# A change to a kernel

A Trainium2 kernel in Tile. Each change is traced through the code before it is run; then its result is given, and at the end why.

## The inputs

From the reference program:

~~~python
D_MODEL = 1024
BATCH = 1
SEQ = 256
DEPTH = 1
GRID_W = 64
CTX_LEN = 256
D_FOURIER = 512
F_GROUPS = 4
F_GROUP_DIM = D_FOURIER // F_GROUPS
D_RNN = 1024
RNN_HEADS = 8
RNN_BLOCK = D_RNN // RNN_HEADS
CONV_W = 4
CONV_LEFT = 2
LRU_C = 8.0
COL_R0 = D_FOURIER
COL_G0 = COL_R0 + D_RNN
COL_M0 = COL_G0 + D_RNN
D_IN = COL_M0 + 2 * D_MODEL
N_EXPERTS = 32
TOP_K = 4
D_EXPERT = 1024
SWIGLU_ALPHA = 1.702
SWIGLU_LIMIT = 7.0
MOE_BLOCK = 256
EPS = 1e-6
kernel_name = "hybrid_fnet_rglru_moe_dit_block"
_drawn_inputs = setup_inputs
def setup_inputs(seed: int = 0) -> dict:
    key = jax.random.key(seed)
    ks = jax.random.split(key, 32)
    f32 = jnp.float32
    nrm = lambda k, s, sc: jax.random.normal(k, s, f32) * sc
    u = jax.random.uniform(ks[16], (DEPTH, 2, D_RNN), f32, 0.9, 0.999)
    a0 = u ** (1.0 / LRU_C)
    lru_lambda = jnp.log(a0) - jnp.log1p(-a0)
    return {
        "x": nrm(ks[0], (BATCH, SEQ, D_MODEL), 1.0),
        "c": nrm(ks[1], (BATCH, D_MODEL), 1.0),
        "ctx": nrm(ks[2], (BATCH, CTX_LEN, D_MODEL), 1.0),
        "c_ctx": nrm(ks[3], (D_MODEL,), 1.0),
        "w_ada": nrm(ks[4], (DEPTH, D_MODEL, 6 * D_MODEL), 0.5 * D_MODEL ** -0.5),
        "b_ada": nrm(ks[5], (DEPTH, 6 * D_MODEL), 0.01),
        "norm1": 1.0 + nrm(ks[6], (DEPTH, D_MODEL), 0.02),
        "w_in": nrm(ks[7], (DEPTH, D_MODEL, D_IN), D_MODEL ** -0.5),
        "conv_w": nrm(ks[8], (DEPTH, CONV_W, D_RNN), CONV_W ** -0.5),
        "conv_b": nrm(ks[9], (DEPTH, D_RNN), 0.01),
        "gate_a_w": nrm(ks[10], (DEPTH, 2, RNN_HEADS, RNN_BLOCK, RNN_BLOCK), RNN_BLOCK ** -0.5),
        "gate_a_b": nrm(ks[11], (DEPTH, 2, D_RNN), 0.01),
        "gate_x_w": nrm(ks[12], (DEPTH, 2, RNN_HEADS, RNN_BLOCK, RNN_BLOCK), RNN_BLOCK ** -0.5),
        "gate_x_b": nrm(ks[13], (DEPTH, 2, D_RNN), 0.01),
        "lru_lambda": lru_lambda,
        "w_fourier": nrm(ks[14], (DEPTH, D_FOURIER, D_MODEL), D_FOURIER ** -0.5),
        "w_rnn": nrm(ks[15], (DEPTH, D_RNN, D_MODEL), D_RNN ** -0.5),
        "w_out": nrm(ks[17], (DEPTH, D_MODEL, D_MODEL), D_MODEL ** -0.5),
        "norm2": 1.0 + nrm(ks[18], (DEPTH, D_MODEL), 0.02),
        "w_router": nrm(ks[19], (DEPTH, D_MODEL, N_EXPERTS), D_MODEL ** -0.5),
        "b_router": nrm(ks[20], (DEPTH, N_EXPERTS), 0.01),
        "w_gu": nrm(ks[21], (DEPTH, N_EXPERTS, D_MODEL, 2 * D_EXPERT), D_MODEL ** -0.5),
        "b_gu": nrm(ks[22], (DEPTH, N_EXPERTS, 2 * D_EXPERT), 0.01),
        "w_down": nrm(ks[23], (DEPTH, N_EXPERTS, D_EXPERT, D_MODEL), D_EXPERT ** -0.5),
        "b_down": nrm(ks[24], (DEPTH, N_EXPERTS, D_MODEL), 0.01),
        "norm_f": 1.0 + nrm(ks[25], (D_MODEL,), 0.02),
    }
def setup_inputs(seed=0):
    import zlib
    import numpy as np
    out = dict(_drawn_inputs(seed))
    spreads = {}
    factors = {'norm1': 5.685,
     'conv_b': 3.313,
     'gate_a_b': 42.756,
     'gate_x_b': 33.135,
     'norm2': 13.02,
     'b_router': 31.158,
     'b_gu': 46.303,
     'b_down': 193.925,
     'norm_f': 22.294}
    for name, (base, spread) in spreads.items():
        noise = np.random.default_rng([zlib.crc32(name.encode()), seed]).standard_normal(out[name].shape)
        drawn = base * np.exp(spread * noise) if base else spread * noise
        out[name] = __import__('jax').numpy.asarray(drawn.astype(out[name].dtype))
    for name, factor in factors.items():
        out[name] = (out[name] * factor).astype(out[name].dtype)
    return out
~~~

## The kernel

This version passes the check below. Parts that the changes do not touch are left out, as marked.

~~~python
import math
from contextlib import ExitStack
import numpy as np
import concourse.bass as bass
import concourse.tile as tile
from concourse import mybir
from concourse._compat import with_exitstack
import concourse._compat as _compat
def _quiet(msg, *args, **kwargs):
    pass
_compat.warn_once_per_call_stack = _quiet
_compat.log.warn_once_per_call_stack = _quiet
F32 = mybir.dt.float32
F32R = mybir.dt.float32r
BF = mybir.dt.bfloat16
I32 = mybir.dt.int32
U32 = mybir.dt.uint32
AF = mybir.ActivationFunctionType
OP = mybir.AluOpType
AX = mybir.AxisListType
ET = mybir.EngineType
P = 128
T = 256
D = 1024
KD = D // P
DF = 512
NE = 32
TOPK = 4
FE = 1024
CAP = 64
SUB = 32
BOTH = 3 * SUB
EPS = 1e-6
ALPHA = 1.702
LIMIT = 7.0
SLOT = 2048
NSLOT = 19
NT2K = 8
CW = 256
LAST = NE
FIRST = 2
BIG = 3e38
LA = 4
WIDTH = 10
LAG = 0.0
ROOM = 3.59
SLACK = 1.55
SPARE = 0
ORDER = "a g0 a R1 a g1 four0 a a M0 four1 R2 g2 G3 G2 g3 a M4 G1 a R3 a g4 M1 g5 G0 M6 a M5 a f0 M2 a g6 g7 M7 M3 a f1 f2 r0 a f3 r1 a a r2 r3 o0 o1 a o2 o3"
KEEP = "179751691773701935118751"
BIAS = 8
HEAD = "ada0 R0 ada1 ada2 ada3 F0 ada4 F1 ada5 ada6 ada7"
STEPS = "p0 s0 l0 R0 p1 n0 s1 l1 p2 s2 l2 F0 p3 mR01 s3 mR02 l3 p4 mF02 F1 s4 mR03 mF03 l4 p5 mR04 s5 p6 mF14 l5 s6 p7 mF05 l6 mF15 s7 mR06 mF06 l7 mF07 mF17 mR07"
SPLIT = {"R0": "APVP", "F0": "VPVP", "F1": "APVP"}
WARM = 10
HEAD_END = 62.0
STEP = {"R": 5.85, "F": 2.95, "g": 2.85, "G": 2.95, "M": 2.95, "f": 2.95, "r": 2.95, "o": 2.95, "four": 2.0, "ada": 1.05}
def order_of(text):
    n = 0
    for w in text.split():
        if w == "a":
            yield "ada", n
            n += 1
        else:
            yield w.rstrip("0123456789"), int(w[-1])
S_C, S_CC, S_N1, S_N2, S_CW, S_CB, S_GA, S_GX, S_LAM, S_END = 0, 8, 16, 24, 32, 64, 72, 88, 104, 120
C_ID, C_UT, C_IO, C_END = 0, 128, 256, 512
B_CH, B_END = 512, 768
N_C = T // 2 + 1
@with_exitstack
def block_kernel(ctx: ExitStack, tc: tile.TileContext, x, cx, small, b_ada, w_ada0, w_ada, w_in, gate_w,
                 w_f, w_r, w_o, w_rt, b_rt, w_gu, b_gu, w_dn, b_dn, nf, c_a, c_b, out):
    nc = tc.nc
    V, S, G, PE = nc.vector, nc.scalar, nc.gpsimd, nc.tensor
    per = ctx.enter_context(tc.tile_pool(name="per", bufs=1))
    tmp = ctx.enter_context(tc.tile_pool(name="tmp", bufs=1))
    rng = ctx.enter_context(tc.tile_pool(name="rng", bufs=NSLOT))
    psp = ctx.enter_context(tc.tile_pool(name="psp", bufs=8, space=bass.MemoryType.PSUM))
    ctx.enter_context(tc.manual_schedule())
    def bank():
        return psp.tile([P, 512], F32, name="bank")
    def t2k(dt=F32):
        return tmp.tile([P, 512], dt, name="t2k", bufs=NT2K)
    def extra(name, shape=(P, 8 * 67)):
        return tmp.tile(list(shape), F32, name=name)
    def square_sum(src, acc):
        junk = tmp.tile([P, src.shape[-1]], BF, name="t2k", bufs=NT2K)
        S.activation(junk, src, AF.Square, accum_out=acc)
    now = [0.0]
    tf = {"A": 0.0, "V": 0.0, "P": 0.0, "D": 0.0}
    at = {}
    def book(e, cost, after=0.0):
        tf[e] = max(tf[e], now[0], after) + cost
        return tf[e]
    def least(after=0.0, **cost):
        return min(cost, key=lambda e: max(tf[e], now[0], after) + cost[e])
    free = [NSLOT]
    held = {}
    todo = []
    def slot(name, dt=F32):
        assert free[0] > 0, name
        free[0] -= 1
        t = rng.tile([P, SLOT], dt, name="slot")
        held[name] = t
        return t
    def drop(*names):
        for name in names:
            del held[name]
            free[0] += 1
    def load(name, src, a):
        t = slot(name)
        if a == 0:
            nc.sync.dma_start(out=t[:src.shape[0], :src.shape[1]], in_=src)
        else:
            nc.sync.dma_start(out=t.rearrange("p (a f) -> p a f", a=a) if a > 1 else t, in_=src)
        at[name] = book("D", 2.6, now[0] + 1.5) + 2.0
    def pump(keep=0):
        while todo and free[0] > keep:
            load(*todo.pop(0))
    def get(name, a):
        while name not in held:
            load(*todo.pop(0))
        return held[name].rearrange("p (a f) -> p a f", a=a)
# ... lines 124 to 155 left out
    sm = t2k()[:S_END, :P]
    nc.sync.dma_start(out=sm, in_=small)
    ca = per.tile([P, C_END], F32, name="ca")
    nc.sync.dma_start(out=ca, in_=c_a)
    ident = ca[:, C_ID:C_ID + P]
    before = ca[:, C_UT:C_UT + P]
    iota1 = ca[:, C_IO:C_IO + T]
    xs = per.tile([P, 2, D], F32, name="xs")
    hc = slot("hc").rearrange("p (t d) -> p t d", t=2)
    hx = slot("hx").rearrange("p (t d) -> p t d", t=2)
    for a, src in ((xs, x), (hc, cx)):
        for t in range(2):
            nc.sync.dma_start(out=a[:, t], in_=src[t * P:(t + 1) * P])
    b0 = t2k()[:2 * KD, :P]
    nc.sync.dma_start(out=b0, in_=b_ada[0:4].rearrange("a (b f) -> (a b) f", f=P))
    tf["D"] = 8.0
    pump(10)
    def ada_bias(g):
        b4 = t2k()[:4]
        nc.sync.dma_start(out=b4, in_=b_ada[4 * g:4 * g + 4])
        return b4
    def hilo(hi, lo, src, n, after=0.0):
        ca, cv = 0.2 + 0.00083 * n, 0.05 + 0.00074 * n
        if least(after, A=ca, V=cv) == "A":
# ... lines 180 to 185 left out
        if least(t, V=cv, P=cp + LAG) == "V":
# ... lines 187 to 190 left out
    def mm3(p, l, r, start, stop):
        PE.matmul(p, lhsT=l[0], rhs=r[0], start=start, stop=False, skip_group_check=True)
        PE.matmul(p, lhsT=l[0], rhs=r[1], start=False, stop=False, skip_group_check=True)
        PE.matmul(p, lhsT=l[1], rhs=r[0], start=False, stop=stop, skip_group_check=True)
    pt = bank()
    PE.transpose(pt[:, :S_END], sm, ident[:S_END, :S_END])
    smT = per.tile([P, S_END], F32, name="smT")
    V.tensor_copy(smT, pt[:, :S_END])
    sg = tmp.tile([P, 16], F32, name="sg")
    S.activation(sg, smT[:, S_C:S_C + 16], AF.Sigmoid)
    sil = tmp.tile([P, KD, 32], F32, name="ct")
# ... lines 202 to 204 left out
    def rstd_of(ss, n):
        v = tmp.tile([P, 4, 4], F32, name="rs", bufs=3)[:, :, :n]
        V.tensor_scalar(v[:, 0], ss, 0.25 / D, 0.25 * EPS, op0=OP.mult, op1=OP.add)
        S.activation(v[:, 1], v[:, 0], AF.Sqrt)
        V.reciprocal(v[:, 2], v[:, 1])
        for t in range(n):
            V.scalar_tensor_tensor(v[:, 3, t:t + 1], v[:, 2, t:t + 1], v[:, 0, t:t + 1], v[:, 1, t:t + 1],
                                   op0=OP.mult, op1=OP.add)
        V.reciprocal(v[:, 3], v[:, 3])
        return v[:, 3]
    lam = smT[:, S_LAM:S_END]
    sp = per.tile([P, 2, 16], F32, name="sp")
    lw = tmp.tile([P, 4, 16], F32, name="lw")
    def decay():
        G.tensor_scalar(lw[:, 0], lam, -1.0, None, op0=OP.mult)
        V.tensor_tensor(lw[:, 1], lam, lw[:, 0], op=OP.min)
        S.activation(lw[:, 1], lw[:, 1], AF.Exp)
        G.tensor_scalar(lw[:, 2], lw[:, 1], 2.0, None, op0=OP.add)
        V.reciprocal(lw[:, 2], lw[:, 2])
        G.tensor_mul(lw[:, 1], lw[:, 1], lw[:, 2])
        G.tensor_mul(lw[:, 2], lw[:, 1], lw[:, 1])
        G.tensor_scalar(lw[:, 3], lw[:, 2], 1.0 / 19, 1.0 / 17, op0=OP.mult, op1=OP.add)
        for j in (15, 13, 11, 9, 7, 5, 3, 1):
            G.tensor_mul(lw[:, 3], lw[:, 3], lw[:, 2])
            G.tensor_scalar(lw[:, 3], lw[:, 3], 1.0 / j, None, op0=OP.add)
        G.tensor_mul(lw[:, 3], lw[:, 3], lw[:, 1])
        G.tensor_scalar(lw[:, 3], lw[:, 3], 16.0, None, op0=OP.mult)
        G.tensor_scalar(lw[:, 0], lw[:, 0], 0.0, 8.0, op0=OP.max, op1=OP.mult)
        G.tensor_add(sp[:, 1], lw[:, 3], lw[:, 0])
        G.tensor_scalar(sp[:, 0], sp[:, 1], 0.5, None, op0=OP.mult)
        G.tensor_scalar(sp[:, 1], sp[:, 1], -1.0, None, op0=OP.mult)
    decay()
    ss = tmp.tile([P, 4], F32, name="ss", bufs=2)
    S.activation(sg[:, 0:1], sg[:, 0:1], AF.Sqrt)
    for i, src in enumerate((xs[:, 0], xs[:, 1], hc[:, 0], hc[:, 1])):
        if i % 2:
            V.scalar_tensor_tensor(hx[:, 1], src, 1.0, src, op0=OP.mult, op1=OP.mult, accum_out=ss[:, i:i + 1])
# ... lines 242 to 244 left out
    def normed(o):
        for t in range(2):
            S.activation(hx[:, t, o], xs[:, t, o], AF.Copy, scale=rs[:, t:t + 1])
        for t in range(2):
            V.tensor_scalar(hc[:, t, o], hc[:, t, o], rs[:, 2 + t:3 + t], None, op0=OP.mult)
    normed(slice(0, 2 * P))
    def ada_step(p, n, k):
        w = get(f"ada{n}", 4)
        for j in range(4):
            PE.matmul(p[32 * j:32 * j + 32], lhsT=sil[:, k, :], rhs=w[:, j], start=k == 0, stop=False,
                      skip_group_check=True)
        drop(f"ada{n}")
    def ada_end(p, b4, m):
        for j in range(4):
            PE.matmul(p[32 * j:32 * j + 32], lhsT=ident[0:4, j:j + 1].to_broadcast([4, 32]), rhs=b4,
                      start=False, stop=True, skip_group_check=True)
        S.activation(m, p, AF.Copy)
        return m
    def ada_cols(m):
        p = bank()
        for c in range(4):
            PE.transpose(p[:, c * P:(c + 1) * P], m[:, c * P:(c + 1) * P], ident)
        return p.rearrange("p (c v j r) -> p c v j r", c=4, v=2, j=2)
    def ada_row(m, j, dst, scale=1.0):
        p = bank()
        PE.matmul(p, lhsT=ident[:, 32 * j:32 * j + 1].to_broadcast([P, P]), rhs=m, start=True, stop=True)
        S.activation(dst, p, AF.Copy, scale=scale)
    sp_of, bk_of = {}, {}
    def split_half(it, j):
# ... lines 274 to 279 left out
        else:
            raw, key, last = get(f"{n}{c}", KD)[:, 4 * j:4 * j + 4], f"{n}{c}", j
        t = slot(f"{n}{c}s{j}", F32R).rearrange("p (s k f) -> p s k f", s=2, k=4)
        at[it, j] = hilo(t[:, 0], t[:, 1], raw, D, at.get(key, 0.0))
        if n == "f":
# ... lines 285 to 288 left out
    def hparts(k, i, o=0, n=T):
        return [h[:, k, o:o + n] for h in hT[i]]
    def pe_R(c, ks):
        if ks[0] == 0:
            bk_of["R", c] = [bank(), bank()]
        for k in ks:
            t = sp_of[("R", c), k // 4]
            for i in range(2):
                for a in range(2):
                    mm3(bk_of["R", c][i][:, a * T:(a + 1) * T], [t[:, s, k % 4, i * P:(i + 1) * P] for s in range(2)],
                        hparts(k, a), k == 0 and a == 0, k == KD - 1)
    def pe_w(it, j, acts):
        if j == 0:
            bk_of[it] = bank()
        t = sp_of[it, j]
        for k in range(4 * j, 4 * j + 4):
            for i in range(2):
                mm3(bk_of[it][:, i * T:(i + 1) * T], [t[:, s, k % 4, i * P:(i + 1) * P] for s in range(2)], acts(k),
                    k == 0 and i == 0, k == KD - 1)
    def pe_t(it, ks, acts):
        if ks[0] == 0:
            bk_of[it] = bank()
        for k in ks:
            t = sp_of[it, k // 4]
            for i in range(2):
                mm3(bk_of[it][:, i * T:(i + 1) * T], acts(k, i), [t[:, s, k % 4] for s in range(2)],
                    k == 0 and i == 0, k == KD - 1)
    def pe_f(it, j):
        if j == 0:
            bk_of[it] = bank()
        t = sp_of[it, 0]
        for g in range(4):
            mm3(bk_of[it][:, j * T:(j + 1) * T], [t[:, s, g, j * P:(j + 1) * P] for s in range(2)],
                [yTs[:, s, g] for s in range(2)], g == 0 and j == 0, g == 3)
    def two(p):
        return p.rearrange("p (a t) -> p a t", a=2)
    Z, U, A, L, GP, PG = {}, {}, {}, {}, {}, {}
    yl = None
    def tap(j, h):
        return smT[:, S_CW + j * KD + h:S_CW + j * KD + h + 1]
    def conv_z(c):
        ub = per.tile([P, 2, 512], F32, name="row")
        for i in range(2):
            h, p = 2 * c + i, bk_of["R", c][i]
            z = Z[h] = extra(f"b{h % 4}").rearrange("p (r l) -> p r l", r=8)
            U[h] = ub[:, i]
            S.activation(z[:, :, 2:66], p.rearrange("p (r l) -> p r l", r=8), AF.Copy)
# ... lines 336 to 342 left out
    def conv_u(h):
        e = V
        at["u", h] = book("V", 3.8, at["z", h])
        z, u = Z.pop(h), U[h]
        e.tensor_copy(z[:, 1:4, 0:2], z[:, 0:3, 64:66])
        e.tensor_copy(z[:, 0:3, 66:67], z[:, 1:4, 2:3])
        uu = u.rearrange("p (r l) -> p r l", r=8)
        e.tensor_scalar(uu, z[:, :, 0:64], tap(0, h), smT[:, S_CB + h:S_CB + h + 1], op0=OP.mult, op1=OP.add)
        for j in (1, 2, 3):
            e.scalar_tensor_tensor(uu, z[:, :, j:j + 64], tap(j, h), uu, op0=OP.mult, op1=OP.add)
    def gate_split(h):
        gw, us = [t2k(F32R), t2k(F32R)], [t2k(F32R), t2k(F32R)]
        key = f"gates{h // 4}"
        t = hilo(gw[0], gw[1], get(key, 4)[:, h % 4], 512, at[key])
        if h % 4 == 3:
            drop(key)
        at[("g", h), 0] = max(t, hilo(us[0], us[1], U[h], 512, at["u", h]))
        GP[h] = gw, us
    def pe_gates(h):
        gw, us = GP.pop(h)
        PG[h] = []
        for d in range(2):
            for i in range(2):
                p = bank()
                o = (2 * i + d) * P
                mm3(p, [g[:, o:o + P] for g in gw], us, True, True)
                PG[h].append(p)
    def lru_gates(h):
        if h % 2 == 0:
            L["a"] = slot(f"La{h}").rearrange("p (h d t) -> p h d t", h=2, d=2)
        A[h] = L["a"][:, h % 2]
        l = L[h] = slot(f"L{h}").rearrange("p (a d t) -> p a d t", a=2, d=2)
        for d in range(2):
            for i, s0 in ((0, S_GA), (1, S_GX)):
                c = s0 + d * KD + h
                S.activation(l[:, i, d], PG[h][2 * d + i], AF.Sigmoid, bias=smT[:, c:c + 1])
                t = book("A", 0.7 if d or i else 2.0)
            at["t", h] = book("P", 1.55, t)
            G.tensor_mul(l[:, 1, d], l[:, 1, d], U[h])
    def lru_decay(h):
        l = L[h]
        for d in range(2):
            c = d * KD + h
            S.activation(A[h][:, d], l[:, 0, d], AF.Exp, scale=sp[:, 1, c:c + 1])
            S.activation(l[:, 0, d], l[:, 0, d], AF.Tanh, scale=sp[:, 0, c:c + 1])
            at["d", h] = book("A", 1.45 if d or h % 2 else 2.7)
            V.scalar_tensor_tensor(l[:, 1, d], A[h][:, d], 1.0, l[:, 1, d], op0=OP.add, op1=OP.mult)
            at["b", h, d] = book("V", 1.06, at["d", h])
    def lru_sqrt(c):
        for h in (2 * c, 2 * c + 1):
            S.activation(L[h][:, 0], L[h][:, 0], AF.Sqrt)
            at["s", h] = book("A", 1.05 if h % 2 else 2.35)
    def lru_scan(h, d):
        l = L[h]
        V.tensor_mul(l[:, 0, d], l[:, 0, d], l[:, 1, d])
        a, b, y = A[h][:, d], l[:, 0, d], l[:, 1, d]
        if d == 0:
            V.tensor_tensor_scan(y, a, b, 0.0, op0=OP.mult, op1=OP.add)
        else:
            V.tensor_tensor_scan(y[:, T - 1::-1], a[:, T - 1::-1], b[:, T - 1::-1], 0.0, op0=OP.mult, op1=OP.add)
            V.tensor_tensor_scan(y[:, 2 * T - 1:T - 1:-1], a[:, 2 * T - 1:T - 1:-1], b[:, 2 * T - 1:T - 1:-1],
                                 y[:, 0:1], op0=OP.mult, op1=OP.add)
        at["sc", h, d] = book("V", 2.75 if d else 3.55, max(at["s", h], at["b", h, d]))
    def lru_out(h):
        nonlocal yl
        l = L[h]
        if yl is None:
            yl = slot("yl").rearrange("p (k t) -> p k t", k=KD)
        e, n, cost = (V, "V", 0.42) if least(V=0.42, P=1.1) == "V" else (G, "P", 1.1)
        at["y", h] = book(n, cost, at["sc", h, 1])
        e.tensor_add(yl[:, h], l[:, 1, 0, T:], l[:, 1, 1, T:])
        drop(f"L{h}")
        if h % 2:
            drop(f"La{h - 1}")
    az = []
    def fourier(i):
        nonlocal yTs
        if i == 0:
            for g in range(4):
# ... lines 422 to 432 left out
            return
        yTs = slot("yT", F32R).rearrange("p (s g t) -> p s g t", s=2, g=4)
        for g in range(4):
            if g % 2 == 0:
# ... lines 437 to 450 left out
        drop("ft")
    gl, yTs, ysp, ms = None, None, [], []
    mg, there = {}, set()
    def merge_slot(i):
        if i not in mg:
            mg[i] = slot(f"mg{i}").rearrange("p (k t) -> p k t", k=KD)
        return mg[i]
    n_gl = 0
    ft = zf = None
    units, pending = [], []
    def add(level, needs, engines, f, *args):
        units.append((level, len(at) + len(units), needs, engines, f, args))
        units.sort(key=lambda u: u[0])
    def slots_of(f):
        return 2 if f is ys_part and not ysp else 1 if f is lru_out and yl is None else 0
    def run_unit(force=False):
        for u in units:
            if all(k in at and (force or at[k] <= now[0] + SLACK) for k in u[2]) \
                    and (force or min(tf[e] for e in u[3]) < now[0] + ROOM and free[0] >= slots_of(u[4])):
                units.remove(u)
                u[4](*u[5])
                return True
        return False
    ada_p, ada_b = {}, {}
    g1b = None
    mod2 = per.tile([P, 2, KD], F32, name="mod2")
    wrt = tmp.tile([P, KD, NE], F32, name="gw")
    ss2 = tmp.tile([P, 2, 4], F32, name="ss2")
    pl = []
    def tokens(k, t):
        return hparts(k, 1, t * P, P)
    def x_half(k):
        return hparts(k, 1)
    def pre(it, j):
        n, c = it
        if n == "g":
            gate_split(c)
        elif n in w_of or n == "f":
            split_half(it, j)
    def mid(it, j):
# ... lines 491 to 497 left out
        elif n in "GM":
# ... lines 499 to 509 left out
        elif n == "ada":
# ... lines 511 to 515 left out
            if k == KD - 1:
                m = per.tile([P, 512], F32, name="m2") if g == 2 else t2k()
                ada_b[g] = ada_end(ada_p[g], ada_b[g], m)
                done_ada[g] = True
        if n == "f":
            if j:
                drop(f"f{c}s0")
        elif n in w_of:
            drop(f"{n}{c}s{j}")
    def ys_part(q):
        nonlocal ysp
        if not ysp:
            ysp = [slot(f"ys{s}", F32R).rearrange("p (k t) -> p k t", k=KD) for s in range(2)]
        o = slice(4 * q, 4 * q + 4)
        e, n, cost = (V, "V", 1.2) if least(V=1.2, P=2.3) == "V" else (G, "P", 2.3)
        e.tensor_mul(gl[:, o], gl[:, o], yl[:, o])
        at["ys", q] = hilo(ysp[0][:, o], ysp[1][:, o], gl[:, o], D, book(n, cost))
        if q:
            drop("gl", "yl")
    def post(it, j):
        nonlocal gl, ms, g1b, n_gl
        n, c = it
        banks[0] -= {"R": 2, "g": 4}.get(n, 1) * (j == 1 or n == "g") if n not in ("ada", "four") else n == "ada" and c % 8 == 7
# ... lines 539 to 545 left out
        elif n == "G" and j:
            if gl is None:
                gl = slot("gl").rearrange("p (k t) -> p k t", k=KD)
            V.tensor_copy(gl[:, 2 * c:2 * c + 2], two(bk_of[it]))
            book("V", 0.7)
# ... lines 551 to 592 left out
        elif n == "r" and j:
            if not ms:
                ms = [slot(f"ms{s}", F32R).rearrange("p (k t) -> p k t", k=KD) for s in range(2)]
            o = slice(2 * c, 2 * c + 2)
            V.scalar_tensor_tensor(mg[1][:, o], mg[1][:, o], 1.0, two(bk_of[it]), op0=OP.add, op1=OP.mult)
# ... lines 598 to 621 left out
    ones = per.tile([P, P], F32, name="ones")
    V.memset(ones, 1.0)
    lb = per.tile([P, NE], F32, name="lb")
    bt = per.tile([3 * NE, 2 * FE], BF, name="bt")
    sel = per.tile([3 * NE, NE], BF, name="sel")
    brt = per.tile([1, NE], F32, name="brt")
    iota0 = per.tile([P, NE], F32, name="iota0")
    V.tensor_scalar(iota0, iota1[:, :NE], -1.0, None, op0=OP.add)
    def bias_load():
        raw = slot("bias")
        at["bias"] = book("D", 2.5) + 2.0
        for g in range(3):
            nc.sync.dma_start(out=raw[g * NE:(g + 1) * NE], in_=b_gu)
        V.tensor_add(sel, ident[:3 * NE, :NE], ident[:3 * NE, NE:2 * NE])
        V.tensor_add(sel, sel, ident[:3 * NE, 2 * NE:3 * NE])
# ... lines 637 to 649 left out
    def router_tables():
        p = bank()
        for k in range(KD):
            PE.matmul(p[:, :NE], lhsT=mod2[:, 0, k:k + 1].to_broadcast([P, P]), rhs=wrt[:, k, :],
                      start=k == 0, stop=False)
        PE.matmul(p[:, :NE], lhsT=ones[0:1, :], rhs=brt, start=False, stop=True)
        V.tensor_copy(lb, p[:, :NE])
        V.tensor_mul(wrt, wrt, mod2[:, 1].unsqueeze(2).to_broadcast([P, KD, NE]))
    def residual(c, p):
        s = slice(c * CW, (c + 1) * CW)
        q = t2k()
        for t in range(2):
            V.tensor_mul(q[:, t * T:(t + 1) * T], p[:, t], g1b[c // 2][:, (c % 2) * CW:(c % 2 + 1) * CW])
            V.tensor_add(xs[:, t, s], xs[:, t, s], q[:, t * T:(t + 1) * T])
            square_sum(xs[:, t, s], ss2[:, t, c:c + 1])
    lq = {}
    def logits_t(c, engines="V"):
        q = lq[c] = t2k()
        n = 2 * T // len(engines)
        pT = [bank()[:, :n] for _ in engines]
        for i in range(4):
            t, o = i // 2, i * P
            PE.transpose(pT[o // n][:, o % n:o % n + P], xs[:, t, (2 * c + i % 2) * P:(2 * c + i % 2 + 1) * P], ident)
        for i, e in enumerate(engines):
            if e == "A":
                S.activation(q[:, i * n:(i + 1) * n], pT[i], AF.Copy)
            else:
                V.tensor_copy(q[:, i * n:(i + 1) * n], pT[i])
    def logits(c):
        if not pl:
            pl.extend([bank(), bank()])
        q = lq.pop(c)
        for t in range(2):
            for i in range(2):
                k = 2 * c + i
                PE.matmul(pl[t][:, :NE], lhsT=q[:, (2 * t + i) * P:(2 * t + i + 1) * P], rhs=wrt[:, k, :],
                          start=k == 0, stop=k == KD - 1)
    def small_tiles():
        return 4 * len(GP) + len(az) + 2 * (g1b is not None) + any(g not in (0, 2) and not done_ada[g] for g in ada_p)
    def may_pre(it):
        return it[0] != "g" or at.get(("u", it[1]), 1e9) <= now[0] + 1.0 and small_tiles() + 4 < NT2K
    done_ada = {1: False, 2: False}
    banks = [0]
    def banks_of(s):
        (n, c), j = s
        return {"R": 2, "g": 4, "four": 2}.get(n, 1) * (j == 0) if n != "ada" else (c % 8 == 0) + 2 * (c % 8 == 7)
# ... lines 696 to 709 left out
    sel2 = tmp.tile([P, 2], F32, name="sel2")
    V.tensor_reduce(sel2, ident.rearrange("p (j r) -> p r j", j=4)[:, :2], op=OP.add, axis=AX.X)
    mod = per.tile([P, 2, 2, KD], F32, name="mod")
    def warm(n):
        p = bank()
        for _ in range(n):
            PE.matmul(p[:, :P], lhsT=ident, rhs=ident, start=True, stop=True)
    bc = tmp.tile([P, 2 * KD], F32, name="bc")
    p = bank()
    PE.transpose(p[:, :2 * KD], b0, ident[:2 * KD, :2 * KD])
    V.tensor_copy(bc[:, :KD], p[:, :KD])
    V.tensor_scalar(bc[:, KD:], p[:, KD:2 * KD], 1.0, None, op0=OP.add)
    warm(WARM)
    def vectors(c):
# ... lines 724 to 735 left out
    def modulate(c):
        p, pk, m = hp[c]
        p = p[:, T:T + 4].rearrange("p (v r) -> p v r", v=2)
        for v in range(2):
            PE.matmul(p[:, v], lhsT=m[:, v * P:(v + 1) * P], rhs=sel2, start=True, stop=True)
        V.tensor_scalar(mod[:, :, 0, c], p[:, 0], bc[:, c:c + 1], None, op0=OP.add)
        V.tensor_scalar(mod[:, :, 1, c], p[:, 1], bc[:, KD + c:KD + c + 1], smT[:, S_N1 + c:S_N1 + c + 1],
                        op0=OP.add, op1=OP.mult)
# ... lines 744 to 749 left out
    def low(c):
        v = hp.pop(c)
        for a in range(2):
            V.tensor_sub(hT[a][1][:, c], v[:, a * T:(a + 1) * T], hT[a][0][:, c])
    hp = {}
    hT = []
    for j in range(2):
        hT.append([slot(f"hT{j}{s}", F32R).rearrange("p (k t) -> p k t", k=KD) for s in "hl"])
    heads = [(w[0], int(w[-1])) for w in SPLIT]
    n_of = dict.fromkeys(heads, 0)
    def head_mm(it, c):
        ks = range(n_of[it], c + 1)
        n_of[it] = c + 1
        if it[0] == "R":
            pe_R(it[1], ks)
        else:
            pe_t(it, ks, tokens)
    n_heads = len(heads)
    for w in STEPS.split():
# ... lines 769 to 780 left out
        else:
            raw = get(w, KD)
            for j in range(2):
                t = sp_of[(n, c), j] = slot(f"{w}s{j}", F32R).rearrange("p (s k f) -> p s k f", s=2, k=4)
                a, b = SPLIT[w][2 * j:2 * j + 2]
                if a == "A":
# ... lines 787 to 789 left out
                (V if b == "V" else G).tensor_sub(t[:, 1], raw[:, 4 * j:4 * j + 4], t[:, 0])
# ... lines 791 to 795 left out
    now[0] = HEAD_END
    ft = slot("ft")
    nc.sync.dma_start(out=ft[:, :B_END], in_=c_b)
    zf = ft[:, B_END:B_END + D].rearrange("p (t f) -> p t f", t=2)
    for it in heads:
# ... lines 801 to 803 left out
    banks[0] = 0
    nc.sync.dma_start(out=wrt, in_=w_rt.rearrange("(k p) e -> p k e", p=P))
    nc.sync.dma_start(out=brt, in_=b_rt)
    left = list(seq)
    made = set()
    def prepare(n, force=False):
        for s in left[:n]:
            if s not in made and (force or may_pre(s[0]) and free[0] > SPARE):
                assert s[0][0] != "g" or small_tiles() + 4 < NT2K, s
                pre(*s)
                made.add(s)
    def ripe(s):
        return (s in made or s[0][0] in ("four", "ada")) and all(at.get(k, 1e9) <= now[0] + SLACK for k in needs(*s))
# ... lines 817 to 858 left out
    g2b = per.tile([P, D], F32, name="row")
# ... lines 860 to 866 left out
    lg = per.tile([P, 2, NE + TOPK], F32, name="lg")
    G.memset(lg[:, :, NE:], -BIG)
    v8 = per.tile([P, 2, 8], F32, name="v8")
    mr = per.tile([P, 2, NE + TOPK], F32, name="mr")
    msk = per.tile([P, 2, NE], F32, name="msk")
    wts = per.tile([P, 2, NE], F32, name="wts")
    pos = per.tile([P, 2, NE], F32, name="pos")
    ex = per.tile([P, 2, 4], F32, name="ex")
    sq = tmp.tile([P, 2], F32, name="sq")
    V.tensor_reduce(sq, ss2, op=OP.add, axis=AX.X)
# ... lines 877 to 883 left out
        V.max(out=v8[:, t], in_=lg[:, t, :NE])
    V.memset(v8[:, :, TOPK:], -BIG)
    for t in range(2):
        V.match_replace(out=mr[:, t], in_to_replace=v8[:, t], in_values=lg[:, t], imm_value=BIG)
    V.tensor_scalar(msk, mr[:, :, :NE], BIG, None, op0=OP.is_equal)
    PE.matmul(p[:, :NE], lhsT=before, rhs=msk[:, 0], start=True, stop=True)
    PE.matmul(p[:, NE:2 * NE], lhsT=before, rhs=msk[:, 1], start=True, stop=False)
# ... lines 891 to 894 left out
    cnt = per.tile([1, NE], I32, name="cnt")
    def col(a, t, e):
        return a[:, t, e:e + 1] if e != "x" else cols[:, (2 if a is wts else 0) + t:(2 if a is wts else 0) + t + 1]
    def pick(parts):
        gm = tmp.tile([P, 2, 3 * CAP], F32, name="gm")[:, :, :sum(n for _, _, n in parts)]
        o = 0
        for e, s0, n in parts:
            for t in range(2):
                V.tensor_scalar(gm[:, t, o:o + n], iota1[:, s0:s0 + n], col(pos, t, e), rs2[:, t:t + 1],
                                op0=OP.is_equal, op1=OP.mult)
            o += n
        return gm
    def gather(gm, tiles):
        n = gm.shape[-1]
        w = min(n, P)
        m = 4 if n <= P else 2
        per_tile = 512 // w
        xT = [tiles[k // per_tile][:, k % per_tile * w:(k % per_tile + 1) * w] for k in range(KD)]
        xM = [tiles[-1][:, k * CAP:(k + 1) * CAP] for k in range(KD)]
        ps = [bank() for _ in range(KD // m)]
        for k in range(KD):
            p = ps[k // m][:, k % m * n:(k % m + 1) * n]
            for t in range(2):
                PE.matmul(p, lhsT=xs[:, t, k * P:(k + 1) * P], rhs=gm[:, t], start=t == 0, stop=t == 1)
        for k in range(KD):
            p = ps[k // m][:, k % m * n:(k % m + 1) * n]
            for o, c in ((xT[k], slice(0, w)), (xM[k], slice(w, n)))[:1 if n <= P else 2]:
                if k % 2:
                    S.activation(o, p[:, c], AF.Identity, bias=mod2[:, 0, k:k + 1], scale=mod2[:, 1, k:k + 1])
                else:
                    V.tensor_scalar(o, p[:, c], mod2[:, 1, k:k + 1], mod2[:, 0, k:k + 1], op0=OP.mult, op1=OP.add)
        return xT, xM
    def one_of(e):
        return sel[:, e:e + 1] if e != "x" else selx
    def gate_up(e, ps, xT, ks):
        for k in ks:
            wt = held[f"gu{e}.{k}"]
            for i, p in enumerate(ps):
                for j in range(2):
                    PE.matmul(p[j * CAP:(j + 1) * CAP], lhsT=xT[k],
                              rhs=wt[:, i * FE + j * 512:i * FE + (j + 1) * 512], start=k == 0, stop=False,
                              skip_group_check=True)
    def gate_bias(e, ps):
        for i, p in enumerate(ps):
            for j in range(2):
                PE.matmul(p[j * CAP:(j + 1) * CAP], lhsT=one_of(e).to_broadcast([3 * NE, CAP]),
                          rhs=bt[:, i * FE + j * 512:i * FE + (j + 1) * 512], start=False, stop=True,
                          skip_group_check=True)
    def up32(e, xT):
        p = bank()
        for k in range(KD):
            wt = held[f"gu{e}.{k}"]
            for j in range(4):
                PE.matmul(p[j * SUB:(j + 1) * SUB], lhsT=xT[k], rhs=wt[:, j * 512:(j + 1) * 512], start=k == 0,
                          stop=False, skip_group_check=True)
        for j in range(4):
            PE.matmul(p[j * SUB:(j + 1) * SUB], lhsT=one_of(e).to_broadcast([3 * NE, SUB]),
                      rhs=bt[:, j * 512:(j + 1) * 512], start=False, stop=True, skip_group_check=True)
        return [p[:CAP], p[CAP:]]
    def swiglu(ps, g, s, u):
        V.tensor_scalar(g, ps[0], LIMIT, None, op0=OP.min)
        S.activation(s, g, AF.Sigmoid, scale=ALPHA)
        V.tensor_scalar(u, ps[1], LIMIT, -LIMIT, op0=OP.min, op1=OP.max)
        V.scalar_tensor_tensor(g, u, 1.0, g, op0=OP.add, op1=OP.mult)
        V.tensor_mul(g, g, s)
        return g
    def act_t(g, aT, r=0):
        n = g.shape[0]
        p = bank()
        for c in range(4):
            PE.transpose(p[:, c * n:(c + 1) * n], g[:, c * P:(c + 1) * P], ident[r:r + n, r:r + n])
        V.tensor_copy(aT[:, :4 * n], p[:, :4 * n])
        return aT
    def down(e, aT, n):
        m = P // n
        w = D // m
        p = bank()
        for k in range(KD):
            wt = held[f"dn{e}.{k // 2}"]
            j, c = divmod(k, 4)
            o = (2 * c + j) * n
            for h in range(m):
                PE.matmul(p[h * n:(h + 1) * n, :w], lhsT=aT[:, o:o + n],
                          rhs=wt[:, (k % 2) * D + h * w:(k % 2) * D + (h + 1) * w],
                          start=k == 0, stop=k == KD - 1, skip_group_check=True)
        return p[:, :w]
    def spread(gw, e, s0, n):
        for t in range(2):
            V.tensor_scalar(gw[t], iota1[:, s0:s0 + n], col(pos, t, e), col(wts, t, e),
                            op0=OP.is_equal, op1=OP.mult)
    def comb(gw, ct):
        p = bank()
        for t in range(2):
            PE.transpose(p[:gw.shape[-1], t * P:(t + 1) * P], gw[:, t], ident)
        V.tensor_copy(ct, p[:gw.shape[-1], :T])
        return ct
    def rows_of(p, y, o):
        for j in range(4):
            V.tensor_mul(y[j // 2][o:o + SUB, j % 2 * 256:(j % 2 + 1) * 256], p[j * SUB:(j + 1) * SUB],
                         g2b[j * SUB:(j + 1) * SUB, j * 256:(j + 1) * 256])
    def block_x(s0, work):
        b = [extra(f"b{i}")[:, :512] for i in range(4)]
        x, _ = gather(pick([("x", s0, CAP)]), [b[0]])
        ps = [bank(), bank()]
        gate_up("x", ps, x, range(KD))
        gate_bias("x", ps)
        g = swiglu(ps, work[:, :512], b[2], b[3])
        gwx = tmp.tile([P, 2, P], F32, name="gwx")[:, :, :CAP]
        ct = tmp.tile([P, T], F32, name="ctx")[:CAP]
        spread([gwx[:, t] for t in range(2)], "x", s0, CAP)
        aT = act_t(g, b[0])
        comb(gwx, ct)
        p = down("x", aT, CAP)
        for j in range(2):
            V.tensor_mul(b[2 + j][:CAP], p[j * CAP:(j + 1) * CAP], g2b[j * CAP:(j + 1) * CAP, j * 512:(j + 1) * 512])
        for t in range(2):
            for h in range(2):
                PE.matmul(acc[t][h], lhsT=ct[:, t * P:(t + 1) * P], rhs=b[2 + h][:CAP], start=False, stop=False,
                          skip_group_check=True)
    gm = pick([(0, 0, CAP), (1, 0, CAP)])
    V.tensor_copy(cnt, pc[0:1, :NE])
    xT, xM = gather(gm, [t2k(), t2k()])
    for t in range(2):
        V.tensor_scalar(ex[:, t, 0:1], v8[:, t, 0:1], -1.0, None, op0=OP.mult)
        S.activation(wts[:, t], lg[:, t, :NE], AF.Exp, bias=ex[:, t, 0:1])
        V.scalar_tensor_tensor(wts[:, t], wts[:, t], 1.0, msk[:, t], op0=OP.mult, op1=OP.mult, accum_out=ex[:, t, 1:2])
        V.reciprocal(ex[:, t, 2:3], ex[:, t, 1:2])
        V.tensor_scalar(wts[:, t], wts[:, t], ex[:, t, 2:3], None, op0=OP.mult)
    acc = [[bank() for _ in range(2)] for _ in range(2)]
    def add_start(bd):
        wT = t2k()
        V.tensor_mul(bd, bd, g2b[:NE])
        p = bank()
        for t in range(2):
            PE.transpose(p[:NE, t * P:(t + 1) * P], wts[:, t], ident)
        V.tensor_copy(wT[:NE, :T], p[:NE, :T])
        for t in range(2):
            for j in range(2):
                s = slice(j * 512, (j + 1) * 512)
                PE.matmul(acc[t][j], lhsT=wT[:NE, t * P:(t + 1) * P], rhs=bd[:, s], start=False, stop=False,
                          skip_group_check=True)
                PE.matmul(acc[t][j], lhsT=ident, rhs=xs[:, t, s], start=False, stop=False, skip_group_check=True)
        drop("bd")
    _, counts = nc.values_load_multi_w_load_instructions(
        cnt, engines=[ET.PE, ET.Activation, ET.DVE],
        skip_runtime_bounds_check_because="a count of tokens, from 0 to 256 by construction")
    base = per.tile([P, NE], F32, name="base")
    posx = per.tile([P, 2, NE], F32, name="posx")
    more = per.tile([1, NE + 1], I32, name="more")
    lw2 = tmp.tile([NE, 4], F32, name="lw2")
    def leftover():
        p = bank()
        for t in range(2):
            PE.matmul(p[:NE, 0:1], lhsT=msk[:, t], rhs=ones[:, 0:1], start=t == 0, stop=t == 1)
        V.memset(base, float(BOTH))
        V.memset(base[:, :FIRST], float(CAP))
        PE.transpose(p[:NE, 1:2], base[0:1], ident[0:1, 0:1])
        V.tensor_copy(lw2[:, 3:4], p[:NE, 1:2])
        V.tensor_tensor(lw2[:, 0:1], p[:NE, 0:1], lw2[:, 3:4], op=OP.is_gt)
        for t in range(2):
            V.tensor_sub(posx[:, t], pos[:, t], base)
        p = bank()
        PE.matmul(p[:NE, 0:1], lhsT=before[:NE, :NE], rhs=lw2[:, 0:1], start=True, stop=True)
        PE.matmul(p[:NE, 1:2], lhsT=before[:NE, :NE], rhs=ones[:NE, 0:1], start=True, stop=True)
        V.tensor_copy(lw2[:, 1:3], p[:NE, 0:2])
        s2 = tmp.tile([NE, NE], F32, name="s2")
        V.tensor_scalar(s2, iota0[:NE], lw2[:, 1:2], lw2[:, 0:1], op0=OP.is_equal, op1=OP.mult)
        p = bank()
        PE.matmul(p[0:1, :NE], lhsT=lw2[:, 2:3], rhs=s2, start=True, stop=True)
        PE.matmul(p[0:1, NE:NE + 1], lhsT=lw2[:, 0:1], rhs=ones[:NE, 0:1], start=True, stop=True)
        V.tensor_copy(more, p[0:1, :NE + 1])
    cols = selx = nfb = n_more = None
    def last_slots():
        nonlocal cols, selx, nfb
        nfb = slot("nfb")[:, :D]
        nc.sync.dma_start(out=nfb, in_=bass.AP(tensor=nf.tensor, offset=nf.offset, ap=[[0, P], [1, D]]))
        with tc.If(n_more > 0):
            with tc.For_i(0, n_more) as i:
                e = nc.values_load(more[0:1, bass.ds(i, 1)], min_val=0, max_val=NE - 1,
                                   skip_runtime_bounds_check_because="the index of an expert by construction")
                for k in range(KD):
                    t = held[f"gux.{k}"] = rng.tile([P, SLOT], F32, name="slot")
                    nc.sync.dma_start(out=t, in_=w_gu[bass.ds(e * D + k * P, P), :])
                for k in range(KD // 2):
                    t = held[f"dnx.{k}"] = rng.tile([P, SLOT], F32, name="slot")
                    nc.sync.dma_start(out=t.rearrange("p (a f) -> p a f", a=2),
                                      in_=w_dn[bass.ds(e * FE + 2 * k * P, 2 * P), :].rearrange("(a p) f -> p a f", p=P))
                cols = tmp.tile([P, 4], F32, name="cols")
                for t in range(2):
                    V.tensor_copy(cols[:, t:t + 1], posx[:, t, bass.ds(e, 1)])
                    V.tensor_copy(cols[:, 2 + t:3 + t], wts[:, t, bass.ds(e, 1)])
                work = rng.tile([P, SLOT], F32, name="slot")
                selx = tmp.tile([3 * NE, 1], BF, name="selx")
                V.tensor_copy(selx, sel[:, bass.ds(e, 1)])
                for s0 in (0, CAP, 2 * CAP):
                    block_x(s0, work)
    def add_rows(ct, y, start=False, stop=False):
        for t in range(2):
            for j in range(2):
                PE.matmul(acc[t][j], lhsT=ct[:, t * P:(t + 1) * P], rhs=y[j], start=start, stop=stop,
                          skip_group_check=True)
    yx = [extra(n)[:, :512] for n in ("b2", "b3")]
    for y in yx:
        G.memset(y, 0.0)
    gwx = tmp.tile([P, 2, P], F32, name="gwx")
    G.memset(gwx, 0.0)
    def third_down(e, g):
        b = t2k()
        gw3, ct3 = b[:, :2 * CAP].rearrange("p (t c) -> p t c", t=2), b[:CAP, 256:]
        for t in range(2):
            V.tensor_scalar(gw3[:, t].rearrange("p (h c) -> p h c", h=2),
                            iota1[:, 2 * SUB:3 * SUB].unsqueeze(1).to_broadcast([P, 2, SUB]), col(pos, t, e),
                            col(wts, t, e), op0=OP.is_equal, op1=OP.mult)
        aT = act_t(g[CAP:], t2k(), CAP)
        comb(gw3, ct3)
        rs = [slice(j * SUB, (j + 1) * SUB) for j in range(2)]
        rows_of(down(e, aT, SUB), [g[r] for r in rs], 0)
        for t in range(2):
            for j in range(2):
                PE.matmul(acc[t][j], lhsT=ct3[rs[j], t * P:(t + 1) * P], rhs=g[rs[j]], start=False, stop=False,
                          skip_group_check=True)
    b1 = extra("b1")[:CAP, :512]
    G.memset(b1, 0.0)
    g_of, aT_of = {}, {}
    def loaded(name):
        pump()
        while name not in held:
            load(*todo.pop(0))
    def up(e):
        loaded(f"gu{e}.{KD - 1}")
        xs_of = [q[:, e % 2 * CAP:(e % 2 + 1) * CAP] for q in xT]
        g = g_of[e] = t2k()
        if e < FIRST:
            ps = [bank(), bank()]
            for k in range(KD):
                gate_up(e, ps, xs_of, [k])
                drop(f"gu{e}.{k}")
                pump()
            gate_bias(e, ps)
            swiglu(ps, g, t2k(), t2k())
            return
        swiglu(up32(e, [q[:, :SUB] for q in xs_of]), g[:CAP], t2k()[:CAP], t2k()[:CAP])
        with tc.If(counts[e] > SUB):
            swiglu(up32(e, [q[:, SUB:] for q in xs_of]), b1, t2k()[:CAP], t2k()[:CAP])
        with tc.If(counts[e] > 2 * SUB):
            swiglu(up32(e, [q[:, e % 2 * SUB:(e % 2 + 1) * SUB] for q in xM]), g[CAP:], t2k()[CAP:], t2k()[CAP:])
        for k in range(KD):
            drop(f"gu{e}.{k}")
        pump()
    def turn(e):
        p = bank()
        aT = aT_of[e] = t2k()
        if e < FIRST:
            parts = [(g_of[e], P)]
        else:
            parts = [(g_of[e][:CAP], CAP), (b1, CAP)]
        for i, (g, n) in enumerate(parts):
            for c in range(4):
                o = i * 256 + c * n
                PE.transpose(p[:, o:o + n], g[:, c * P:(c + 1) * P], ident[:n, :n])
        S.activation(aT, p, AF.Copy)
    up(0)
    turn(0)
    for e in range(LAST):
        i, final = (e - FIRST) % 4, e >= LAST - 2
        more_x = e % 2 == 0 and e + 2 < LAST
        if more_x:
            gm = pick([(e + 2, 0, CAP), (e + 3, 0, CAP), (e + 2, CAP, SUB), (e + 3, CAP, SUB)])
        if e < FIRST:
            if e == 0:
                gw = tmp.tile([P, 2, P], F32, name="gw")
            spread([gw[:, t, e * CAP:(e + 1) * CAP] for t in range(2)], e, 0, CAP)
        else:
            if i == 0:
                gw = tmp.tile([P, 2, P], F32, name="gw")
                if e > FIRST:
                    gwx = tmp.tile([P, 2, P], F32, name="gwx")
            spread([gw[:, t, i * SUB:(i + 1) * SUB] for t in range(2)], e, 0, SUB)
            if final:
                spread([gw[:, t, (i + 2) * SUB:(i + 3) * SUB] for t in range(2)], e, SUB, SUB)
            else:
                spread([gwx[:, t, i * SUB:(i + 1) * SUB] for t in range(2)], e, SUB, SUB)
        if e + 1 < LAST:
            up(e + 1)
        if more_x:
            xT, xM = gather(gm, [t2k(), t2k(), t2k()])
        loaded(f"dn{e}.{KD // 2 - 1}")
        aT = aT_of.pop(e)
        if e == 3:
            leftover()
        if e == 5:
            add_start(held["bd"][:NE, :D])
        if e == 6:
            n_more = nc.values_load(more[0:1, NE:NE + 1], min_val=0, max_val=NE,
                                    skip_runtime_bounds_check_because="a count of experts by construction")
        if e < FIRST:
            if e == 0:
                yp = [per.tile([P, 512], F32, name="m2"), extra("b0")[:, :512]]
            else:
                ct = comb(gw, tmp.tile([P, T], F32, name="ct"))
            p = down(e, aT, CAP)
            for j in range(2):
                r = slice(j * CAP, (j + 1) * CAP)
                V.tensor_mul(yp[j][e * CAP:(e + 1) * CAP], p[r], g2b[r, j * 512:(j + 1) * 512])
        else:
            if i == 0:
                add_rows(ct, yp, start=e == FIRST)
                if e > FIRST:
                    add_rows(ctx4, yx)
                yp = yx if final else [per.tile([P, 512], F32, name="m2"), extra("b0")[:, :512]]
            if i == 3 or e == LAST - 1:
                ct = comb(gw, tmp.tile([P, T], F32, name="ct"))
                if i == 3:
                    ctx4 = comb(gwx, tmp.tile([P, T], F32, name="ctx"))
            rows_of(down(e, aT, SUB), yp, i * SUB)
            with tc.If(counts[e] > SUB):
                rows_of(down(e, aT[:, 256:], SUB), yx, (i + 2 if final else i) * SUB)
            with tc.If(counts[e] > 2 * SUB):
                third_down(e, g_of[e])
        del g_of[e]
        for k in range(KD // 2):
            drop(f"dn{e}.{k}")
        if e + 1 < LAST:
            turn(e + 1)
    add_rows(ct, yx, stop=True)
    last_slots()
    ss3 = tmp.tile([P, 4], F32, name="ss", bufs=2)
    S.activation(ss2[:, 0, 0:1], ss2[:, 0, 0:1], AF.Sqrt)
    parts = [(t, j, slice(j * 512, (j + 1) * 512)) for t in range(2) for j in range(2)]
    for t, j, s in parts:
        square_sum(acc[t][j], ss3[:, 2 * t + j:2 * t + j + 1])
        if (t, j) != (1, 1):
            V.tensor_mul(xs[:, t, s], acc[t][j], nfb[:, s])
    s2 = tmp.tile([P, 2], F32, name="sq")
    V.tensor_reduce(s2, ss3.rearrange("p (t j) -> p t j", t=2), op=OP.add, axis=AX.X)
    rs3 = rstd_of(s2, 2)
    for t, j, s in parts:
        r = rs3[:, t:t + 1]
        if (t, j) == (1, 1):
            V.scalar_tensor_tensor(xs[:, t, s], acc[t][j], r, nfb[:, s], op0=OP.mult, op1=OP.mult)
        elif j == 0:
            S.activation(xs[:, t, s], xs[:, t, s], AF.Copy, scale=r)
        else:
            V.tensor_scalar(xs[:, t, s], xs[:, t, s], r, None, op0=OP.mult)
        nc.sync.dma_start(out=out[t * P:(t + 1) * P, s], in_=xs[:, t, s])
def _constants():
    ca = np.zeros((P, C_END), np.float32)
    ca[:, C_ID:C_ID + P] = np.eye(P)
    ca[:, C_UT:C_UT + P] = np.triu(np.ones((P, P)), 1)
    ca[:, C_IO:C_IO + T] = np.arange(1, T + 1)[None, :]
    l, k = np.meshgrid(np.arange(T), np.arange(T), indexing="ij")
    th = 2 * np.pi * ((l * k) % T) / T
    dft = np.concatenate([np.cos(th)[:, :N_C], np.sin(th)[:, 1:T // 2]], 1).reshape(2, P, T).transpose(1, 0, 2)
    l, k = np.meshgrid(np.arange(P), np.arange(P), indexing="ij")
    th = 2 * np.pi * ((l * k) % P) / P
    s = 1.0 / math.sqrt(T * P)
    cb = np.concatenate([dft.reshape(P, 2 * T), s * np.cos(th), -s * np.sin(th)], 1).astype(np.float32)
    return ca, cb
def _tiles(w, c):
    k, n = w.shape[0] // P, w.shape[1] // c
    return w.reshape(k, P, n, c).transpose(2, 1, 0, 3).reshape(n, P, k * c)
def _layout(inputs):
    a = {k: np.asarray(v) for k, v in inputs.items()}
    rows = [a[n].reshape(-1, P) for n in ("c", "c_ctx", "norm1", "norm2", "conv_w", "conv_b", "gate_a_b",
                                         "gate_x_b", "lru_lambda")]
    ca, cb = _constants()
    gates = np.stack([a[n].reshape(2, 2, 4, P, P) for n in ("gate_a_w", "gate_x_w")])
    r = {
        "x": a["x"].reshape(T, D),
        "ctx": a["ctx"].reshape(T, D),
        "small": np.concatenate(rows, 0),
        "b_ada": a["b_ada"].reshape(12, 512),
        "w_ada0": a["w_ada"].reshape(KD, P, 6, KD, P)[:, :, :2].transpose(3, 1, 0, 2, 4).reshape(KD, P, SLOT),
        "w_ada": a["w_ada"].reshape(KD, P, 3, SLOT)[:, :, 1:].transpose(2, 0, 1, 3),
        "w_in": _tiles(a["w_in"].reshape(D, -1), CW),
        "gate_w": gates.transpose(2, 4, 3, 0, 1, 5).reshape(2, P, SLOT),
        "w_fourier": _tiles(a["w_fourier"].reshape(DF, D), 512),
        "w_rnn": _tiles(a["w_rnn"].reshape(D, D), CW),
        "w_out": _tiles(a["w_out"].reshape(D, D), CW),
        "w_router": a["w_router"].reshape(D, NE),
        "b_router": a["b_router"].reshape(1, NE),
        "w_gu": a["w_gu"].reshape(NE * D, 2 * FE),
        "b_gu": a["b_gu"].reshape(NE, 2 * FE),
        "w_down": a["w_down"].reshape(NE * FE, D),
        "b_down": a["b_down"].reshape(NE, D),
        "norm_f": a["norm_f"].reshape(D),
        "const_a": ca,
        "const_b": cb,
    }
    return {k: np.ascontiguousarray(v) for k, v in r.items()}
def kernel(**inputs):
    import concourse.bacc as _bacc
    from concourse.bass_utils import run_bass_kernel_spmd as _run
    arrays = {f"in_{k}": v for k, v in _layout(inputs).items()}
    nc = _bacc.Bacc("TRN2", target_bir_lowering=False, num_devices=1)
    args = [nc.dram_tensor(k, v.shape, mybir.dt.from_np(v.dtype), kind="ExternalInput").ap()
            for k, v in arrays.items()]
    args.append(nc.dram_tensor("out_0", (T, D), F32, kind="ExternalOutput").ap())
    with tile.TileContext(nc) as tc:
        block_kernel(tc, *args)
    r = _run(nc, [arrays], core_ids=[0])
    return r.results[0]["out_0"].reshape(1, T, D)
~~~

## The check

Each version is built for the chip and then run in the instruction-level simulator with its race detector on. The run must end, and the outputs must be finite and agree with the reference within bounds. A version can fail by a data race, a semaphore race, a deadlock, NaN or inf, wrong values, a read of memory that it has not written, or a refusal by the build. The simulator fills memory that was never written with NaN and refuses most reads of bytes that still belong to an earlier tile. Tile gives a tile its slot at its first write; tiles of one tag take their slots in the order in which the code first writes them, while other ready work may be reordered; a deadlock over slots is found when the kernel is built. The race detector takes semaphore waits and drains, with what follows from them, as order. Queue order serves between TensorE's matmuls and transposes, except in the row-tile case below; on another engine it does not order a compute instruction's write after an earlier compute instruction's read, whatever the distance. It also counts as data races, when nothing orders them, two engines on one PSUM bank and 32-partition quadrant, reads included; two matmuls from different row tiles of one tiling mode into one bank and quadrant; and two Pool instructions in which different Q7 cores both read or both write the same 16 partitions, the cores being counted from each operand's start partition. A wait on an engine's compute instruction covers its earlier compute instructions. Most reads of SBUF or PSUM bytes last written under another tensor's name are refused, padding included.

## Change 1, to the kernel above

~~~diff
--- before.py
+++ after.py
@@ -993,8 +993,8 @@
             V.tensor_mul(y[j // 2][o:o + SUB, j % 2 * 256:(j % 2 + 1) * 256], p[j * SUB:(j + 1) * SUB],
                          g2b[j * SUB:(j + 1) * SUB, j * 256:(j + 1) * 256])
     def block_x(s0, work):
-        b = [extra(f"b{i}")[:, :512] for i in range(4)]
-        x, _ = gather(pick([("x", s0, CAP)]), [b[0]])
+        b = [work[:, i * 512:(i + 1) * 512] for i in range(4)]
+        x, _ = gather(pick([("x", s0, CAP)]), [b[1]])
         ps = [bank(), bank()]
         gate_up("x", ps, x, range(KD))
         gate_bias("x", ps)
@@ -1002,7 +1002,7 @@
         gwx = tmp.tile([P, 2, P], F32, name="gwx")[:, :, :CAP]
         ct = tmp.tile([P, T], F32, name="ctx")[:CAP]
         spread([gwx[:, t] for t in range(2)], "x", s0, CAP)
-        aT = act_t(g, b[0])
+        aT = act_t(g, b[1])
         comb(gwx, ct)
         p = down("x", aT, CAP)
         for j in range(2):
@@ -1065,9 +1065,7 @@
         V.tensor_copy(more, p[0:1, :NE + 1])
     cols = selx = nfb = n_more = None
     def last_slots():
-        nonlocal cols, selx, nfb
-        nfb = slot("nfb")[:, :D]
-        nc.sync.dma_start(out=nfb, in_=bass.AP(tensor=nf.tensor, offset=nf.offset, ap=[[0, P], [1, D]]))
+        nonlocal cols, selx
         with tc.If(n_more > 0):
             with tc.For_i(0, n_more) as i:
                 e = nc.values_load(more[0:1, bass.ds(i, 1)], min_val=0, max_val=NE - 1,
@@ -1207,6 +1205,11 @@
                 if i == 3:
                     ctx4 = comb(gwx, tmp.tile([P, T], F32, name="ctx"))
             rows_of(down(e, aT, SUB), yp, i * SUB)
+            if e == LAST - 2:
+                turn(LAST - 1)
+            elif final:
+                nfb = slot("nfb")[:, :D]
+                nc.sync.dma_start(out=nfb, in_=bass.AP(tensor=nf.tensor, offset=nf.offset, ap=[[0, P], [1, D]]))
             with tc.If(counts[e] > SUB):
                 rows_of(down(e, aT[:, 256:], SUB), yx, (i + 2 if final else i) * SUB)
             with tc.If(counts[e] > 2 * SUB):
@@ -1214,28 +1217,26 @@
         del g_of[e]
         for k in range(KD // 2):
             drop(f"dn{e}.{k}")
-        if e + 1 < LAST:
+        if e < LAST - 2:
             turn(e + 1)
+    last_slots()
     add_rows(ct, yx, stop=True)
-    last_slots()
     ss3 = tmp.tile([P, 4], F32, name="ss", bufs=2)
     S.activation(ss2[:, 0, 0:1], ss2[:, 0, 0:1], AF.Sqrt)
     parts = [(t, j, slice(j * 512, (j + 1) * 512)) for t in range(2) for j in range(2)]
     for t, j, s in parts:
         square_sum(acc[t][j], ss3[:, 2 * t + j:2 * t + j + 1])
-        if (t, j) != (1, 1):
+        if t == 0:
             V.tensor_mul(xs[:, t, s], acc[t][j], nfb[:, s])
     s2 = tmp.tile([P, 2], F32, name="sq")
     V.tensor_reduce(s2, ss3.rearrange("p (t j) -> p t j", t=2), op=OP.add, axis=AX.X)
     rs3 = rstd_of(s2, 2)
     for t, j, s in parts:
         r = rs3[:, t:t + 1]
-        if (t, j) == (1, 1):
+        if t:
             V.scalar_tensor_tensor(xs[:, t, s], acc[t][j], r, nfb[:, s], op0=OP.mult, op1=OP.mult)
-        elif j == 0:
+        else:
             S.activation(xs[:, t, s], xs[:, t, s], AF.Copy, scale=r)
-        else:
-            V.tensor_scalar(xs[:, t, s], xs[:, t, s], r, None, op0=OP.mult)
         nc.sync.dma_start(out=out[t * P:(t + 1) * P, s], in_=xs[:, t, s])
 def _constants():
     ca = np.zeros((P, C_END), np.float32)
~~~

### Trace

1. Diff in order.
- `block_x` head: the four scratch views become 512-column quarters of `work` (pool `rng`, tag "slot"), replacing tiles "b0".."b3". The gathered activations go to `b[1]`.
- `block_x` middle: `act_t` writes `b[1]`.
- `last_slots`: no longer allocates or loads `nfb`.
- Expert loop: at e=30 `turn(31)` moves ahead of the two Ifs. At e=31 the `nfb` slot and its DMA come there.
- Loop tail: `turn(e + 1)` runs only for e < 30. `last_slots()` moves ahead of `add_rows(ct, yx, stop=True)`.
- Final norm: row block t=0 takes multiply then ScalarE scale. Row block t=1 takes one `scalar_tensor_tensor` from `acc`.

2. Do the quarters of `work` fit and stay apart? `work` is [128, 2048] F32, so `b[3]` is columns 1536 to 2047, inside. The call is `swiglu(ps, work[:, :512], b[2], b[3])`, so g is quarter 0, x and aT are quarter 1, s is quarter 2 and u is quarter 3. Had x stayed in `b[0]` it would share bytes with g; the diff moves it to `b[1]`. All four are distinct while live.

3. `gather` with n=64: w=64, m=4, per_tile=8, so every `xT[k]` is `tiles[0][:, k*64:(k+1)*64]`, with k=7 ending at column 512. It takes 2 banks. `xM` slices `tiles[-1]` within the same width and is unused, since n <= P picks one target. Evacuation writes all 8 ranges, 128 partitions each, before `gate_up` reads them.

4. First writes in `work`: `V.tensor_scalar(g, ...)` fills quarter 0, Sigmoid fills quarter 2, the clamp fills quarter 3, each [128, 512]. `act_t` has n=128 and writes `aT[:, :512]` in full. `down` with n=64 reads o = (2c+j)*64, at most 448, to column 512. The accumulating matmuls read `b[2 + h][:CAP]`, which `V.tensor_mul(b[2 + j][:CAP], ...)` has just written. No NaN is reachable here.

5. Could aT overwrite x too early? x is read by the PE in `gate_up`. The aT copy waits for transposes of g, g waits for `ps`, and `ps` follows all of `gate_up` on the PE. So the overwrite has a data chain behind it as well as Tile's tracking of the tile. Second trip (s0=64): ScalarE and VectorE write quarter 1 after `down` of trip one read aT. Those are cross-engine write-after-reads on one tile, and the y products, which need `down`'s output, stand between on VectorE. For ScalarE, Tile's access history on `work` makes the wait. The third trip repeats this.

6. Is s overwritten by y while still being read? `V.tensor_mul(g, g, s)` reads quarter 2. The y write needs `down`, which needs aT, which needs transposes of that very g. The PE link orders completion.

7. The critical order question: `last_slots` now runs before `add_rows(ct, yx, ...)`. `yx` is held in `extra("b2")` and `extra("b3")`. The old `block_x` asked for fresh "b2" and "b3" with one buffer each, which with this new order would block on `yx` still awaiting its read. The new line `b = [work[:, i * 512:(i + 1) * 512] for i in range(4)]` asks for none, so `yx` keeps its bytes.

8. Other tags inside the loop body that might evict something needed later: "gwx", "ctx", "gm", "cols", "selx". The outer `ct` is tag "ct", not "ctx": at e=31, i=(31-2)%4=1 and `e == LAST - 1` gives `comb(gw, tmp.tile(..., name="ct"))`, and ctx4 is not remade. ctx4 (made at e=29) was last read at e=30, i=0. The outer `gwx` made at e=30 is never written because final spreads go to `gw`. `gm` has no later reader. Nothing pending is displaced.

9. `acc` flags: the group opens at e=2 with `start=e == FIRST`. `block_x` adds with start=False, stop=False, and the closing `add_rows` has stop=True last. Addition order changes only rounding. Per the Trainium skill's page on PSUM, a matmul without the first flag adds where written bits are set; all four acc banks are fully written by then, and no start=True touches them afterwards. Banks: 4 for acc, then at most gather 2, later `ps` 2 plus one more; `ps` is read out by swiglu before aT, so the peak stays at 8 or under, unchanged.

10. `turn(31)` at e=30. Does its input exist? `if e + 1 < LAST: up(e + 1)` ran `up(31)` earlier in this same trip, including the conditional write to `b1`. `turn` reads `g_of[31][:CAP]` and `b1`. The If bodies of e=30 read the outer `aT`, popped before, and `g_of[30]`; `turn`'s own aT is a function local, so `aT[:, 256:]` is still expert 30's. `third_down` writes rows of `g_of[30]` only. At e=31, `aT_of.pop(31)` finds the entry, and e=29 still calls `turn(30)` since 29 < 30. No expert is missed or doubled.

11. Tag "t2k", 8 buffers: in `third_down(30)` the live tiles are g30, g31, the new aT31, `b` and the aT copy, which makes 5. The three gather tiles have their last reader in `up(31)`, before. Could strict rotation bite instead? Up to nine t2k tiles, g30 through g31, are already taken with g30 still needed in the kernel that passes, so freed slots serve, and five fit. PSUM at `turn(31)`: acc 4, `down`'s bank and one for the transposes, 6 of 8.

12. `nfb`: at e=30 `e == LAST - 2` takes the first branch, so only e=31 reaches `elif final`, once. The assignment is in `block_kernel` itself, where the name is bound, and the final norm reads it there. Slots: the dn31 tiles hold 4. The 13 tiles of the `last_slots` body plus nfb fit 19 before, so at most 5 others are held, leaving at least 10 free at e=31. In the loop, 13 + 1 is as before. `nfb` is a live tile until the end, so no weight load may take its slot. It is written over 128 partitions and 1024 columns; its reads cover columns 0 to 1023.

13. Final norm. t=0: `V.tensor_mul(xs[:, 0, s], acc, nfb)` then Copy scaled by r gives acc*nfb*r. t=1: (acc*r)*nfb, one PSUM input and one SBUF input, legal on VectorE. ScalarE's `square_sum` and VectorE share each acc bank; Tile serialises two engines on one bank. `xs` is overwritten after `gather` in `last_slots` and `add_start` read it, across PE dependencies that Tile tracks through `xs`; for t=0 the acc read itself follows all PE work into acc.

14. Left-out lines (todo list, `bias_part`, the setup around `g2b`) do not bear on the changed names. Weighing: the riskiest access is the late read of `yx` after the conditional loop; it is closed by `block_x` drawing its four scratch views from `work`. The second is the early `turn(31)`, closed by `up(31)` standing before it in trip 30. No fault remains, so the forecast is a pass.

Verdict before the run: it passes the check (chance of passing: 93 in 100).

### Result

The version passed the check. It also gave the right result on a Trainium2 chip.

## Why change 1 passed

A near version deadlocked:

~~~text
DeadlockException: Deadlock detected!
Tile b2_13511 (needed by I-13457, BassTileConditionalBlock from kernel.py::1069) is waiting for a slot of tag 'b2' (without tag= or offset=, a tile's tag is its name) of pool 'tmp' (bufs=1); all of that tag's slots are held by b2_3202.
If the tiles on a line above must be live at the same time, raise bufs= for their tag or give some of them another tag.
  line 1294, in kernel: with tile.TileContext(nc) as tc:
~~~

From that version to this one:

~~~diff
--- before.py
+++ after.py
@@ -994,6 +994,6 @@
                          g2b[j * SUB:(j + 1) * SUB, j * 256:(j + 1) * 256])
     def block_x(s0, work):
-        b = [extra(f"b{i}")[:, :512] for i in range(4)]
-        x, _ = gather(pick([("x", s0, CAP)]), [b[0]])
+        b = [work[:, i * 512:(i + 1) * 512] for i in range(4)]
+        x, _ = gather(pick([("x", s0, CAP)]), [b[1]])
         ps = [bank(), bank()]
         gate_up("x", ps, x, range(KD))
@@ -1003,5 +1003,5 @@
         ct = tmp.tile([P, T], F32, name="ctx")[:CAP]
         spread([gwx[:, t] for t in range(2)], "x", s0, CAP)
-        aT = act_t(g, b[0])
+        aT = act_t(g, b[1])
         comb(gwx, ct)
         p = down("x", aT, CAP)
~~~

The change calls `last_slots()` before `add_rows(ct, yx, stop=True)`, so the leftover experts' block is issued while `yx` still awaits its last read. `yx` is `extra("b2")` and `extra("b3")`, tags of pool "tmp" with one slot each.

The near version kept `b = [extra(f"b{i}")[:, :512] for i in range(4)]` in `block_x`. Its message says that b2_13511, needed by a BassTileConditionalBlock, waits for the slot of tag 'b2' (bufs=1), held by b2_3202. That holder is the `yx` tile: its reader, the final `add_rows`, stands behind the conditional block, and the block waits for the slot. The message names b2 only; b3 has the same shape. The rule comes from the message: a new tile of a full tag waits until the holder is released.

The passing line `b = [work[:, i * 512:(i + 1) * 512] for i in range(4)]` requests no such tile. The four quarters exactly fill the 2048 columns of `work`. The gathered input and `aT` use `b[1]`, the SwiGLU result uses quarter 0, and `b[2]` and `b[3]` hold scratch and then the output products.

In the kernel before the change, `add_rows(ct, yx, stop=True)` preceded `last_slots()`, so `yx` had no later reader when `block_x` asked for b2.

The trace in hindsight. The forecast was right. Step 7 decided it: it named the b2 and b3 block that the near version's message reports for b2, and the `work` line that avoids it.

Step 11 miscounts "Up to nine t2k tiles, g30 through g31". From g30 to g31 inclusive there are eleven: seven in `up(30)`, two in `third_down(29)`, one in `turn(30)`, then g31; nine lie between. The live count of five holds.

Step 10's "writes rows of `g_of[30]` only" is too narrow: `third_down` also fills two t2k tiles and adds into `acc`. None of these is an input of `turn(31)`.

The pass settles for this build the slot supply that step 12 inferred and the bank supply of step 9. Step 14 set the left-out lines aside.

To carry over. When a block that requests tiles of a single-buffer tag is moved ahead of the last read of a tile holding that tag, check every tag it requests, conditional bodies included, against the tiles still awaiting a read.
